# A change to a kernel

A Trainium2 kernel in Tile for eight cores. Each change is traced through the code before it is run; then its result is given, and at the end why.

## The inputs

From the reference program:

~~~python
D_MODEL = 1024
BATCH = 1
SEQ = 512
DEPTH = 1
GRID_W = 64
DILATED_GROUPS = ((128, 1), (512, 4), (2048, 16))
N_GROUPS_A = len(DILATED_GROUPS)
HEADS_PER_GROUP_A = 8
HEAD_DIM_A = 64
N_HEADS_A = N_GROUPS_A * HEADS_PER_GROUP_A
GROUP_WIDTH_A = HEADS_PER_GROUP_A * HEAD_DIM_A
A_QKV_WIDTH = 3 * N_HEADS_A * HEAD_DIM_A
BAND_BLK = 64
N_HEADS_B = 8
N_KV_B = 2
GQA_GROUP_B = N_HEADS_B // N_KV_B
HEAD_DIM_B = 128
B_Q_WIDTH = N_HEADS_B * HEAD_DIM_B
B_KV_WIDTH = N_KV_B * HEAD_DIM_B
ROPE_THETA = 10000.0
Q_BLOCK = 128
N_BRANCHES = 2
GATE_WIDTH = N_BRANCHES * D_MODEL
IN_WIDTH = A_QKV_WIDTH + B_Q_WIDTH + 2 * B_KV_WIDTH + GATE_WIDTH
N_BUCKETS = 32
MAX_DISTANCE = 1024
D_FF = 2816
EPS = 1e-6
NEG_INF = -1e30
kernel_name = 'hybrid_dilated_axial_gqa_macaron'
_drawn_inputs = setup_float32
def setup_float32(seed: int = 0) -> dict:
    key = jax.random.key(0)
    ks = jax.random.split(key, 24)
    f32 = jnp.float32
    def w(k, shape, fan_in):
        return jax.random.normal(k, shape, f32) * (fan_in ** -0.5)
    def gain(k, shape):
        return 1.0 + 0.05 * jax.random.normal(k, shape, f32)
    L, D = DEPTH, D_MODEL
    return {
        'x': jax.random.normal(ks[0], (BATCH, SEQ, D), f32),
        'ffn1_norm': gain(ks[1], (L, D)),
        'ffn1_w1': w(ks[2], (L, D, D_FF), D),
        'ffn1_w3': w(ks[3], (L, D, D_FF), D),
        'ffn1_w2': w(ks[4], (L, D_FF, D), D_FF),
        'mix_norm': gain(ks[5], (L, D)),
        'w_in': w(ks[6], (L, D, IN_WIDTH), D),
        'b_gate': 0.02 * jax.random.normal(ks[7], (L, GATE_WIDTH), f32),
        'q_norm': gain(ks[8], (L, HEAD_DIM_B)),
        'k_norm': gain(ks[9], (L, HEAD_DIM_B)),
        'rel_bias': 0.5 * jax.random.normal(ks[10], (N_BUCKETS, N_HEADS_A), f32),
        'w_branch_a': w(ks[11], (L, GROUP_WIDTH_A, D), GROUP_WIDTH_A),
        'w_branch_b': w(ks[12], (L, B_Q_WIDTH, D), B_Q_WIDTH),
        'w_out': w(ks[13], (L, D, D), D),
        'ffn2_norm': gain(ks[14], (L, D)),
        'ffn2_w1': w(ks[15], (L, D, D_FF), D),
        'ffn2_w3': w(ks[16], (L, D, D_FF), D),
        'ffn2_w2': w(ks[17], (L, D_FF, D), D_FF),
        'final_norm': gain(ks[18], (D,)),
    }
def setup_float32(seed=0):
    import zlib
    import numpy as np
    out = dict(_drawn_inputs(seed))
    spreads = {}
    factors = {'mix_norm': 7.809, 'b_gate': 8.0, 'q_norm': 8.0, 'k_norm': 8.0, 'ffn2_norm': 2.898}
    for name, (base, spread) in spreads.items():
        noise = np.random.default_rng([zlib.crc32(name.encode()), seed]).standard_normal(out[name].shape)
        drawn = base * np.exp(spread * noise) if base else spread * noise
        out[name] = __import__('jax').numpy.asarray(drawn.astype(out[name].dtype))
    for name, factor in factors.items():
        out[name] = (out[name] * factor).astype(out[name].dtype)
    return out
def setup_inputs():
    return {k: jnp.asarray(v).astype(jnp.bfloat16) for k, v in setup_float32(0).items()}
~~~

## The kernel

This version passes the check below.

~~~python
import math
import numpy as np
import ml_dtypes
import concourse.bass as bass
from concourse import mybir
BF = mybir.dt.bfloat16
F32 = mybir.dt.float32
HF = mybir.dt.float16
ALU = mybir.AluOpType
ACTF = mybir.ActivationFunctionType
AX = mybir.AxisListType
CORES = ("core_a", "core_b", "hbm")
GROUPS = [list(range(8))]
NCH = 2
EPS = 1e-6
NEG = -1e30
FT = ((0, 128), (128, 128), (256, 96))
def input_shard_spec():
    return {
        "ffn1_w1": (None, None, CORES),
        "ffn1_w3": (None, None, CORES),
        "ffn1_w2": (None, CORES, None),
        "ffn2_w1": (None, None, CORES),
        "ffn2_w3": (None, None, CORES),
        "ffn2_w2": (None, CORES, None),
        "w_branch_a": (None, None, CORES),
        "w_branch_b": (None, None, CORES),
        "w_out": (None, CORES, None),
    }
def _bucket(rel):
    n, max_exact = 16, 8
    a = np.abs(rel)
    af = np.maximum(a, 1).astype(np.float32)
    large = max_exact + (
        np.log(af / np.float32(max_exact)) / np.float32(math.log(1024 / max_exact)) * (n - max_exact)
    ).astype(np.int32)
    large = np.minimum(large, n - 1)
    return np.where(rel > 0, n, 0) + np.where(a < max_exact, a, large)
def _bias_onehot():
    d = np.arange(256) - 127
    out = np.zeros((33, 9, 256), np.float32)
    for i in range(9):
        if i < 7:
            rel = 4 * d + (i - 3)
            ok = np.abs(rel) <= 64
            b = _bucket(rel)
        elif i == 7:
            ok = np.abs(d) <= 64
            b = _bucket(d * 4)
        else:
            ok = (d % 4 == 0)
            b = _bucket((d // 4) * 16)
        for n in range(256):
            out[b[n] if ok[n] else 32, i, n] = 1.0
    return out.reshape(33, 9 * 256).astype(ml_dtypes.bfloat16)
def _rope_tables():
    pos = np.arange(512)
    tok = 4 * (pos % 128) + pos // 128
    freq = (10000.0 ** (-np.arange(32, dtype=np.float32) / 32)).astype(np.float32)
    ang = np.concatenate(
        [(tok // 64).astype(np.float32)[:, None] * freq, (tok % 64).astype(np.float32)[:, None] * freq], axis=1
    )
    c = np.repeat(np.cos(ang).T, 2, axis=0)
    s = np.repeat(np.sin(ang).T, 2, axis=0)
    t = np.stack([c, s], axis=1).reshape(128, 2, 2, 2, 8, 16)
    return t.transpose(0, 2, 1, 4, 3, 5).reshape(128, 1024).astype(np.float16)
def kernel(tc, ins, outs):
    nc = tc.nc
    pe, dve, act, pool_e, sp = nc.tensor, nc.vector, nc.scalar, nc.gpsimd, nc.sync
    out = outs[0]
    ident_np = np.eye(128, dtype=np.float32)
    swap_np = np.zeros((128, 128), np.float32)
    for i in range(64):
        swap_np[2 * i + 1, 2 * i] = -1.0
        swap_np[2 * i, 2 * i + 1] = 1.0
    c_mats = nc.inline_tensor(np.concatenate([ident_np, swap_np, ident_np[::-1]], axis=1).astype(ml_dtypes.bfloat16), name="c_mats")
    c_hot = nc.inline_tensor(_bias_onehot(), name="c_hot")
    c_rope = nc.inline_tensor(_rope_tables(), name="c_rope")
    vec_dram = nc.dram_tensor("bias_vec", [9, 256], BF)
    pid = sp.partition_id()
    import contextlib
    with contextlib.ExitStack() as st:
        W = st.enter_context(tc.sbuf_pool(name="wts", bufs=1))
        A = st.enter_context(tc.sbuf_pool(name="acts", bufs=1))
        T = st.enter_context(tc.sbuf_pool(name="tmp", bufs=2))
        PS = st.enter_context(tc.psum_pool(name="ps", bufs=4))
        PB = st.enter_context(tc.psum_pool(name="pb", bufs=2))
        def bank():
            return PS.tile([128, 512], F32, name="bank", tag="bank")
        def big():
            return PB.tile([128, 1024], F32, name="big", tag="big")
        agr = [[A.tile([128, 8, 8, 32], HF, name=f"agr{s}{c}") for c in range(NCH)] for s in range(3)]
        rsr = [[A.tile([128, 8, 256], HF, name=f"rsr{s}{c}") for c in range(NCH)] for s in range(3)]
        ob_all = [A.tile([128, 8, 256], HF, name=f"ob_all{c}") for c in range(NCH)]
        oa_all = [A.tile([64, 8, 256], HF, name=f"oa_all{c}") for c in range(NCH)]
        fin_all = [A.tile([64, 8, 512], BF, name=f"fin_all{c}") for c in range(NCH)]
        bufs = [t for l in agr[1:] + rsr for t in l] + ob_all + oa_all + fin_all
        cc = st.enter_context(
            tc.collective(replica_groups=GROUPS, shared_outs=[t[:] for t in bufs], sems=16)
        )
        sems = list(cc.sems)
        def gather(dst, src):
            s = sems.pop(0)
            inc = cc.remote_dma_broadcast_einops(dst, src, remote_sem=s, repeat="R p f -> S p R f")
            cc.wait_inc(s, inc, acquire=[dst])
            return cc.last_trigger
        def scatter(dst, src):
            s = sems.pop(0)
            inc = cc.remote_dma_broadcast_einops(dst, src, remote_sem=s, rearrange="R p S f -> S p R f")
            cc.wait_inc(s, inc, acquire=[dst])
            return cc.last_trigger
        gate = [None]
        DEP = mybir.DependencyInfo(mybir.DependencyClass.Sync, mybir.DependencyReason.DATA)
        queue = []
        def load(dst, src, eng=sp, depth=0):
            d = eng.dma_start(out=dst, in_=src)
            if gate[0] is not None:
                tc.add_manual_dep(d.ins, gate[0].ins.name, DEP, reason="load behind send")
            if depth:
                if len(queue) >= depth:
                    tc.add_manual_dep(d.ins, queue[-depth].ins.name, DEP, reason="bounded loads in flight")
                queue.append(d)
            return d
        st.enter_context(tc.manual_schedule(engines={pe.engine, dve.engine, act.engine, sp.engine}))
        st.enter_context(tc.manual_schedule(engines={pe.engine, dve.engine, act.engine, sp.engine}))
        def wtile(k, n):
            t = W.tile([128, 8, n], BF, name=f"w_{k}", tag=k.replace("ffn2", "ffn1"))
            load(t[:], ins[k][0].rearrange("(k p) c -> p k c", p=128))
            return t
        def w2tile(k):
            t = W.tile([128, 3, 1024], BF, name=f"w_{k}", tag=k.replace("ffn2", "ffn1"))
            load(t[:, 0:2, :], ins[k][0][0:256, :].rearrange("(k p) c -> p k c", p=128))
            load(t[0:96, 2, :], ins[k][0][256:352, :])
            return t
        rows0 = W.tile([8, 128], BF, name="rows0")
        load(rows0[:], ins["ffn1_norm"][0].rearrange("(k p) -> k p", p=128), act)
        rows = W.tile([24, 128], BF, name="rows")
        for i, k in enumerate(("mix_norm", "ffn2_norm", "final_norm")):
            src = ins[k][0] if k != "final_norm" else ins[k][:]
            load(rows[8 * i : 8 * i + 8, :], src.rearrange("(k p) -> k p", p=128), act)
        act.preload_act_table_set("natural_log_exp_and_others")
        SU = st.enter_context(contextlib.ExitStack())
        SU_p = SU.enter_context(tc.sbuf_pool(name="setup", bufs=1))
        xt = SU_p.tile([128, 4, 1024], BF, name="xt")
        xsrc = ins["x"][0].rearrange("(s r) d -> s r d", r=4)
        mats = W.tile([128, 384], BF, name="mats")
        ident, swap, flip = mats[:, 0:128], mats[:, 128:256], mats[:, 256:384]
        load(xt[:, 0:2, :], xsrc[:, 0:2, :])
        load(mats[:], c_mats[:, :])
        w1a = wtile("ffn1_w1", 352)
        load(xt[:, 2:4, :], xsrc[:, 2:4, :])
        w3a = wtile("ffn1_w3", 352)
        w2a = w2tile("ffn1_w2")
        x_own = SU_p.tile([64, 1024], BF, name="x_own")
        load(x_own[:], ins["x"][0, bass.ds(pid * 64, 64), :], depth=2)
        ones = W.tile([128, 128], BF, name="ones")
        dve.memset(ones[:], 1.0)
        onesm = W.tile([128, 128], BF, name="onesm")
        dve.memset(onesm[:], 1.0 / 1024)
        eps_t = W.tile([128, 2], F32, name="eps_t")
        dve.memset(eps_t[:, 0:1], EPS)
        dve.memset(eps_t[:, 1:2], 128.0 * EPS)
        def warm(n):
            ps = bank()
            for i in range(n):
                pe.matmul(ps[:, 0:128], ones[:], onesm[:], start=True, stop=True)
        warm(40)
        gt = W.tile([128, 36], F32, name="gt")
        identh = W.tile([128, 128], HF, name="identh")
        def in_norm_a(c):
            ss = SU_p.tile([128, 2], F32, name=f"ss{c}")
            junk = SU_p.tile([128, 2, 1024], BF, name="junk", tag="junk")
            act.activation(junk[:, 0, :], xt[:, 2 * c, :], ACTF.Square, accum_out=ss[:, 0:1])
            dve.scalar_tensor_tensor(
                junk[:, 1, :], xt[:, 2 * c + 1, :], 1.0, xt[:, 2 * c + 1, :], op0=ALU.mult, op1=ALU.mult, accum_out=ss[:, 1:2]
            )
            act.activation(ss[:], ss[:], ACTF.Ln, bias=eps_t[:, 0:1], scale=1.0 / 1024)
            act.activation(ss[:], ss[:], ACTF.Exp, scale=-0.5)
            dgs = []
            for r in range(2):
                dg = SU_p.tile([128, 128], HF, name=f"dgx{c}{r}")
                dve.tensor_scalar(dg[:], ident, ss[:, r : r + 1], None, op0=ALU.mult)
                dgs.append(dg)
            return dgs
        def in_norm_b(c, dgs):
            hin = agr[0][c]
            for r in range(2):
                for kh in range(2):
                    ps = bank()
                    for k in range(4):
                        kk = 4 * kh + k
                        pe.matmul(
                            ps[:, k * 128 : (k + 1) * 128], xt[:, 2 * c + r, kk * 128 : (kk + 1) * 128], dgs[r][:], start=True, stop=True
                        )
                    if kh == 0:
                        dve.tensor_tensor(
                            hin[:, :, 0:4, 16 * r : 16 * r + 16].rearrange("p R k i -> p k R i"),
                            ps[:].rearrange("p (k R i) -> p k R i", k=4, R=8),
                            gt[:, 0:4].unsqueeze(2).unsqueeze(3).to_broadcast([128, 4, 8, 16]),
                            op=ALU.mult,
                        )
                    else:
                        for k in range(4):
                            act.activation(
                                hin[:, :, 4 + k, 16 * r : 16 * r + 16],
                                ps[:, k * 128 : (k + 1) * 128].rearrange("p (R i) -> p R i", R=8),
                                ACTF.Copy, scale=gt[:, 4 + k : 5 + k],
                            )
        gps = PS.tile([128, 8], BF, name="gps", tag="bank")
        pe.transpose(gps[:], rows0[:], ident[0:8, 0:8])
        dgs0 = in_norm_a(0)
        dve.tensor_copy(gt[:, 0:8], gps[:])
        warm(14)
        in_norm_b(0, dgs0)
        warm(8)
        dgs1 = in_norm_a(1)
        dve.tensor_copy(identh[:], ident)
        xres = [A.tile([128, 8, 32], F32, name=f"xres0{c}") for c in range(NCH)]
        def own_x():
            gps1 = PS.tile([128, 24], BF, name="gps1", tag="bank")
            pe.transpose(gps1[:], rows[:], ident[0:24, 0:24])
            dve.tensor_copy(gt[:, 8:32], gps1[:])
            xps = PS.tile([128, 8, 64], BF, name="xps", tag="bank")
            for k in range(8):
                pe.transpose(xps[:, k, :], x_own[:, k * 128 : (k + 1) * 128], ident[0:64, 0:64])
            xv = xps[:].rearrange("p k (i c r) -> p c k r i", c=2, r=2)
            for c in range(NCH):
                dve.tensor_copy(xres[c][:].rearrange("p k (r i) -> p k r i", r=2), xv[:, c])
        def norm_a(xt, gi):
            sq = T.tile([128, 8, 32], BF, name="sq")
            act.activation(sq[:], xt[:], ACTF.Square)
            gx = T.tile([128, 8, 32], F32, name="gx")
            pool_e.tensor_tensor(
                gx[:], xt[:], gt[:, 8 * gi : 8 * gi + 8].unsqueeze(2).to_broadcast([128, 8, 32]), op=ALU.mult
            )
            return sq, gx
        def norm_b(part, dst):
            sq, gx = part
            ps = bank()
            for k in range(8):
                pe.matmul(ps[:, 0:32], onesm[:], sq[:, k, :], start=(k == 0), stop=(k == 7))
            rs = T.tile([128, 32], F32, name="rs")
            act.activation(rs[:], ps[:, 0:32], ACTF.Ln, bias=eps_t[:, 0:1])
            act.activation(rs[:], rs[:], ACTF.Exp, scale=-0.5)
            dve.tensor_tensor(dst, gx[:], rs[:].unsqueeze(1).to_broadcast([128, 8, 32]), op=ALU.mult)
        def norm_gather(part, s, c):
            h = A.tile([128, 8, 32], HF, name=f"h{s}{c}")
            norm_b(part, h[:])
            return gather(agr[s][c][:].rearrange("p r k i -> p r (k i)"), h[:].rearrange("p k i -> p (k i)"))
        hot = SU_p.tile([33, 9 * 256], BF, name="hot")
        load(hot[:], c_hot[:, :])
        tab = SU_p.tile([33, 4], BF, name="tab")
        dve.memset(tab[:], NEG)
        load(
            tab[0:32, 0:3],
            ins["rel_bias"][:, :].rearrange("b (g h) -> b g h", g=3)[:, :, bass.ds(pid, 1)].rearrange("b g h -> b (g h)"),
        )
        wm = W.tile([128, 8, 7 * 128], BF, name="wm")
        wv = W.tile([128, 8, 320], BF, name="wv")
        w_in = ins["w_in"][0].rearrange("(k p) c -> p k c", p=128)
        def win(dst, col, n):
            load(dst, w_in[:, :, bass.ds(col, n)], depth=2 if n > 64 else 3)
        win(wm[:, :, 384:512], pid * 128 + 4608, 128)
        win(wm[:, :, 512:640], (pid // 4) * 128 + 5632, 128)
        a_dst = {(0, 0): 0, (0, 1): 64, (1, 0): 128, (1, 1): 192, (0, 2): 256, (1, 2): 320}
        rows2 = W.tile([4, 128], BF, name="rows2")
        load(rows2[0:1, :], ins["q_norm"][:, :])
        load(rows2[1:2, :], ins["k_norm"][:, :])
        load(rows2[2:3, :], ins["b_gate"][:, bass.ds(pid * 128, 128)])
        load(rows2[3:4, :], ins["b_gate"][:, bass.ds(pid * 128 + 1024, 128)])
        rope = W.tile([128, 2, 2, 256], HF, name="rope")
        load(rope[:].rearrange("p a b n -> p (a b n)"), c_rope[:, :])
        for (qk, g), o in a_dst.items():
            win(wm[:, :, o : o + 64], pid * 64 + (qk * 1536 + g * 512), 64)
        class Ffn:
            def __init__(self, s, c, w1, w3, w2, ri):
                self.hin, self.c, self.ri = agr[s][c], c, ri
                self.w = (w1, w3, w2)
                self.ps, self.th = {}, {}
                self.u = [T.tile([128, 256], HF, name=f"u{m}") for m in range(3)]
            def up_mm(self, m, j, small=False):
                o, n = FT[m]
                if j == 0:
                    self.ps[m] = bank() if small else big()
                lo = (256 if small else 512) * j
                self.ps[m, j] = self.ps[m][0:n, lo : lo + 256]
                p_ = self.ps[m, j]
                for k in range(8):
                    pe.matmul(p_, self.w[j][:, k, o : o + n], self.hin[:, :, k, :], start=(k == 0), stop=(k == 7))
            def silu(self, m):
                self.silu_a(m)
                self.silu_b(m)
            def silu_a(self, m):
                n = FT[m][1]
                self.th[m] = T.tile([128, 256], F32, name="th")
                t = self.th[m][0:n, :]
                act.activation(t, self.ps[m, 0], ACTF.Exp, scale=-1.0)
                dve.tensor_scalar(t, t, 2.0**60, None, op0=ALU.min)
                act.activation(t, t, ACTF.Ln, bias=1.0)
                act.activation(t, t, ACTF.Exp, scale=-1.0)
            def silu_b(self, m):
                n = FT[m][1]
                t = self.th[m][0:n, :]
                dve.tensor_tensor(t, t, self.ps[m, 0], op=ALU.mult)
                dve.tensor_tensor(self.u[m][0:n, :], t, self.ps[m, 1], op=ALU.mult)
            def up(self, m, mid=None, small=False):
                self.up_mm(m, 0, small)
                if mid:
                    mid()
                self.up_mm(m, 1, small)
                self.silu(m)
            def down_a(self, split=False, wide=False):
                self.ys = A.tile([128, 8, 8, 32], HF, name=f"ys{self.c}", tag=f"ys{self.c}")
                if wide:
                    self.yps = [big(), big(), bank(), bank()]
                else:
                    self.yps = [bank() for _ in range(4)]
                for ms in ((0,), (1,)) if split else ((0, 1),):
                    for f2 in range(4):
                        self.mm(f2, ms)
            def mm(self, f2, ms):
                for j in range(2):
                    f = 2 * f2 + j
                    for m in ms:
                        o, n = FT[m]
                        pe.matmul(
                            self.yps[f2][:, j * 256 : (j + 1) * 256], self.w[2][0:n, m, f * 128 : (f + 1) * 128], self.u[m][0:n, :],
                            start=(m == 0 and j == 0), stop=(m == 2 and j == 1),
                        )
            def down_b(self):
                for f2 in range(4):
                    self.mm(f2, (2,))
                    evac_y(self.ys, self.yps[f2], f2, 0.5)
                return scatter(rsr[self.ri][self.c][:], self.ys[:].rearrange("p r f i -> p r (f i)"))
        def evac_y(ys, ps, f2, scale):
            dst = ys[:, :, 2 * f2 : 2 * f2 + 2, :].rearrange("p r f i -> p f r i")
            src = ps[:, 0:512].rearrange("p (f r i) -> p f r i", f=2, r=8)
            if f2 % 2 == 1:
                act.activation(dst, src, ACTF.Copy, scale=scale)
            else:
                dve.tensor_scalar(dst, src, scale, None, op0=ALU.mult)
        def reduce(ri, c, xold):
            ps = bank()
            for r in range(8):
                pe.matmul(ps[:, 0:256], ident, rsr[ri][c][:, r, :], start=(r == 0), stop=(r == 7))
            xn = A.tile([128, 8, 32], F32, name=f"xres{ri + 1}{c}")
            dve.tensor_tensor(
                xn[:].rearrange("p k i -> p (k i)"), ps[:, 0:256], xold[:].rearrange("p k i -> p (k i)"), op=ALU.add
            )
            return xn
        xs = [xres, [None, None], [None, None]]
        parts = {}
        def chain_a(ri, c):
            xn = reduce(ri, c, xs[ri][c])
            if ri < 2:
                xs[ri + 1][c] = xn
            parts[c] = norm_a(xn, ri + 1)
        def chain_b(ri, c):
            gate[0] = norm_gather(parts[c], ri + 1, c)
        vt = SU_p.tile([128, 18], BF, name="vt")
        def setup_a():
            ps = bank()
            for i in range(9):
                g = max(0, i - 6)
                for h in range(2):
                    j = 2 * i + h
                    pe.matmul(ps[:, j : j + 1], hot[:, j * 128 : (j + 1) * 128], tab[:, g : g + 1], start=True, stop=True)
            dve.tensor_copy(vt[:], ps[:, 0:18])
        def setup_b():
            vps = PS.tile([128, 128], BF, name="vps", tag="bank")
            pe.transpose(vps[0:18, :], vt[:], ident)
            vec_sb = SU_p.tile([18, 128], BF, name="vec_sb")
            dve.tensor_copy(vec_sb[:], vps[0:18, :])
            sp.dma_start(out=vec_dram[:, :].rearrange("a (h n) -> (a h) n", h=2), in_=vec_sb[:])
        f10 = Ffn(0, 0, w1a, w3a, w2a, 0)
        f11 = Ffn(0, 1, w1a, w3a, w2a, 0)
        f10.up_mm(0, 0)
        f10.up_mm(1, 0)
        f10.up_mm(0, 1)
        f10.silu(0)
        f10.up_mm(1, 1)
        f10.silu(1)
        in_norm_b(1, dgs1)
        f10.up(2)
        f10.down_a()
        f11.up_mm(0, 0)
        gate[0] = f10.down_b()
        f11.up_mm(0, 1)
        f11.silu(0)
        own_x()
        setup_a()
        for g in range(3):
            win(wv[:, :, g * 64 : g * 64 + 64], pid * 64 + (3072 + g * 512), 64)
        win(wv[:, :, 192:320], (pid // 4) * 128 + 5888, 128)
        q0p = A.tile([128, 512], HF, name="q0p")
        q1p = A.tile([128, 512], HF, name="q1p")
        q2p = A.tile([128, 512], HF, name="q2p")
        k01 = A.tile([128, 512], HF, name="k01")
        k2p = A.tile([128, 512], HF, name="k2p")
        pool_e.memset(q0p[64:128, :], 0.0)
        pool_e.memset(q1p[0:64, :], 0.0)
        pool_e.memset(q2p[64:128, :], 0.0)
        pool_e.memset(k2p[64:128, :], 0.0)
        qb = A.tile([128, 512], HF, name="qb")
        kb = A.tile([128, 512], HF, name="kb")
        gg = [A.tile([128, 2, 256], F32, name=f"gg{c}") for c in range(NCH)]
        vs = [A.tile([128, 320], HF, name=f"vs{r}") for r in range(4)]
        f11.up(1, lambda: chain_a(0, 0))
        setup_b()
        f11.up(2, lambda: chain_b(0, 0))
        f11.down_a()
        gate[0] = f11.down_b()
        SU.close()
        T1 = st.enter_context(tc.sbuf_pool(name="tmp1", bufs=1, reuse_waits="tile"))
        bias = W.tile([128, 9, 128], BF, name="bias")
        va = vec_dram[:, :]
        toep = bass.AP(tensor=va.tensor, offset=0, ap=[[1, 128], [256, 9], [1, 128]])
        load(bias[:], toep)
        gps2 = PS.tile([128, 64], BF, name="gps2", tag="bank")
        pe.transpose(gps2[:, 0:4], rows2[:], ident[0:4, 0:4])
        dve.tensor_copy(gt[:, 32:36], gps2[:, 0:4])
        bgh = W.tile([128, 2], F32, name="bgh")
        dve.tensor_scalar(bgh[:], gt[:, 34:36], -1.0, None, op0=ALU.mult)
        def perm_out(t, c, lo=0, hi=128):
            return t[lo:hi, 256 * c : 256 * c + 256].rearrange("p (r R i) -> p R r i", r=2, R=8)
        def arr(ps, j, lo=0, hi=128):
            return ps[lo:hi, j * 256 : (j + 1) * 256].rearrange("p (R r i) -> p R r i", r=2, R=8)
        def copy_perm(eng, dst, c, ps, j, lo, hi, plo, phi, scale=None):
            d, s_ = perm_out(dst, c, lo, hi), arr(ps, j, plo, phi)
            if eng is act:
                act.activation(d, s_, ACTF.Copy, scale=1.0 if scale is None else scale)
            elif scale is None:
                dve.tensor_copy(d, s_)
            else:
                dve.tensor_scalar(d, s_, scale, None, op0=ALU.mult)
        def proj(ps, j, hin, mt):
            for k in range(8):
                pe.matmul(
                    ps[:, j * 256 : (j + 1) * 256], wm[:, k, mt * 128 : (mt + 1) * 128], hin[:, :, k, :],
                    start=(k == 0), stop=(k == 7),
                )
        def mix_proj(c, hook_a=None, hook_b=None):
            hin = agr[1][c]
            hps = []
            for r in range(2):
                hp = T.tile([128, 8, 128], HF, name="hp")
                pool_e.tensor_copy(
                    hp[:].rearrange("p k (R i) -> p k R i", R=8),
                    hin[:, :, :, 16 * r : 16 * r + 16].rearrange("p R k i -> p k R i"),
                )
                hps.append(hp)
            ps = bank()
            proj(ps, 0, hin, 3)
            proj(ps, 1, hin, 4)
            sq = T1.tile([128, 512], BF, name="sqb")
            act.activation(sq[:], ps[:], ACTF.Square)
            qg = T1.tile([128, 512], HF, name="qg")
            dve.tensor_scalar(qg[:, 0:256], ps[:, 0:256], gt[:, 32:33], None, op0=ALU.mult)
            dve.tensor_scalar(qg[:, 256:512], ps[:, 256:512], gt[:, 33:34], None, op0=ALU.mult)
            psa = bank()
            proj(psa, 0, hin, 0)
            if hook_a:
                hook_a()
            proj(psa, 1, hin, 1)
            ms = bank()
            pe.matmul(ms[:], ones[:], sq[:], start=True, stop=True)
            rot = bank()
            pe.matmul(rot[:], swap, qg[:], start=True, stop=True)
            if hook_b:
                hook_b()
            rs = T1.tile([128, 512], F32, name="rsb")
            act.activation(rs[:, 0:256], ms[:, 0:256], ACTF.Ln, bias=eps_t[:, 1:2])
            act.activation(rs[:, 256:512], ms[:, 256:512], ACTF.Ln, bias=eps_t[:, 0:1], scale=1.0 / 128)
            rs2 = T1.tile([128, 512], HF, name="rsb2")
            act.activation(rs2[:], rs[:], ACTF.Exp, scale=-0.5)
            t1 = T1.tile([128, 2, 256], HF, name="t1")
            t2 = T1.tile([128, 2, 256], HF, name="t2b")
            dve.tensor_tensor(
                t1[:], qg[:].rearrange("p (j n) -> p j n", j=2), rope[:, c, 0, :].unsqueeze(1).to_broadcast([128, 2, 256]),
                op=ALU.mult,
            )
            dve.tensor_tensor(
                t2[:], rot[:].rearrange("p (j n) -> p j n", j=2), rope[:, c, 1, :].unsqueeze(1).to_broadcast([128, 2, 256]),
                op=ALU.mult,
            )
            t3 = T1.tile([128, 512], HF, name="t3")
            dve.tensor_tensor(t3[:], t1[:].rearrange("p j n -> p (j n)"), t2[:].rearrange("p j n -> p (j n)"), op=ALU.add)
            for j, dst in enumerate((qb, kb)):
                dve.tensor_tensor(perm_out(dst, c), arr(t3, j), arr(rs2, j), op=ALU.mult)
            copy_perm(act, q0p, c, psa, 0, 0, 64, 0, 64, 0.125)
            copy_perm(act, q1p, c, psa, 0, 64, 128, 64, 128, 0.125)
            copy_perm(dve, k01, c, psa, 1, 0, 128, 0, 128)
            ps = bank()
            proj(ps, 0, hin, 2)
            copy_perm(act, q2p, c, ps, 0, 0, 64, 0, 64, 0.125)
            copy_perm(dve, k2p, c, ps, 0, 0, 64, 64, 128)
            for r in range(2):
                ps = bank()
                for k in range(8):
                    pe.matmul(ps[:, 0:320], hps[r][:, k, :], wv[:, k, :], start=(k == 0), stop=(k == 7))
                act.activation(vs[2 * c + r][:], ps[:, 0:320], ACTF.Copy)
        def gate_mm(c, j):
            ps = bank()
            proj(ps, 0, agr[1][c], 5 + j)
            gps_[c, j] = ps
        gps_ = {}
        def gate_ex(c, j):
            d = gg[c][:, j, :].rearrange("p (r R i) -> p R r i", r=2, R=8)
            act.activation(d, arr(gps_[c, j], 0), ACTF.Exp, scale=-1.0, bias=bgh[:, j : j + 1])
        def gate_fin(c):
            g = gg[c]
            dve.tensor_scalar(g[:], g[:], 2.0**60, None, op0=ALU.min)
            act.activation(g[:], g[:], ACTF.Ln, bias=1.0)
            act.activation(g[:], g[:], ACTF.Exp, scale=-1.0)
        mix_proj(0, lambda: chain_a(0, 1), lambda: chain_b(0, 1))
        win(wm[:, :, 640:768], pid * 128 + 6144, 128)
        win(wm[:, :, 768:896], pid * 128 + 7168, 128)
        wba = W.tile([64, 8, 128], BF, name="wba")
        load(wba[:], ins["w_branch_a"][0].rearrange("(k p) c -> p k c", p=64))
        wbb = wtile("w_branch_b", 128)
        wout = W.tile([128, 1024], BF, name="wout")
        load(wout[:], ins["w_out"][0])
        w1b, w3b = wtile("ffn2_w1", 352), wtile("ffn2_w3", 352)
        w2b = w2tile("ffn2_w2")
        mix_proj(1)
        def st_max(ps, n):
            nm = T.tile([128, 1], F32, name="nm", bufs=4)
            dve.tensor_reduce(nm[:], ps[:, 0:n], axis=AX.X, op=ALU.max, negate=True)
            return nm
        def st_x(ps, nm, n):
            p = T.tile([128, 768], HF, name="p")
            sm = T.tile([128, 1], F32, name="sm", bufs=4)
            act.activation(p[:, 0:n], ps[:, 0:n], ACTF.Exp, bias=nm[:], accum_out=sm[:])
            return p, sm
        def st_d(sm):
            dve.reciprocal(sm[:], sm[:])
            dg = T.tile([128, 128], HF, name="dg")
            dve.tensor_scalar(dg[:], ident, sm[:], None, op0=ALU.mult)
            return dg
        def st_p(p, dg, n):
            pts = []
            for lo in range(0, n, 512):
                pt = bank()
                for b in range(min(512, n - lo) // 128):
                    pe.matmul(
                        pt[:, b * 128 : (b + 1) * 128], p[:, lo + b * 128 : lo + (b + 1) * 128], dg[:], start=True, stop=True
                    )
                pts.append(pt)
            return pts
        def st_ev(pt, n, first, pts=None):
            if first:
                pts = T.tile([128, 768], HF, name="pts")
                act.activation(pts[:, 0:512], pt[0][:], ACTF.Copy)
            elif n == 768:
                dve.tensor_copy(pts[:, 512:768], pt[1][:, 0:256])
            return pts
        ob = A.tile([128, 512], HF, name="ob")
        oa = A.tile([64, 512], HF, name="oa")
        def s_b(t):
            qs = slice(t * 128, (t + 1) * 128)
            ps = big()
            pe.matmul(ps[:, 0:512], qb[:, qs], kb[:], start=True, stop=True)
            return ps
        def s_a(t):
            qs = slice(t * 128, (t + 1) * 128)
            ps = big()
            pe.matmul(ps[:, 0:512], q0p[:, qs], k01[:], start=True, stop=False)
            pe.matmul(ps[:, 0:512], flip, bias[:, 3 - t : 7 - t, :].rearrange("p a b -> p (a b)"), start=False, stop=True)
            pe.matmul(ps[:, 512:640], q1p[:, qs], k01[:, qs], start=True, stop=False)
            pe.matmul(ps[:, 512:640], flip, bias[:, 7, :], start=False, stop=True)
            pe.matmul(ps[:, 640:768], q2p[:, qs], k2p[:, qs], start=True, stop=False)
            pe.matmul(ps[:, 640:768], flip, bias[:, 8, :], start=False, stop=True)
            return ps
        def av_b(t, pts):
            qs = slice(t * 128, (t + 1) * 128)
            o_ps = bank()
            for k in range(4):
                pe.matmul(o_ps[:, 0:128], vs[k][:, 192:320], pts[:, k * 128 : (k + 1) * 128], start=(k == 0), stop=(k == 3))
            return lambda: dve.tensor_copy(ob[:, qs], o_ps[:, 0:128])
        def av_a(t, pts):
            qs = slice(t * 128, (t + 1) * 128)
            o_ps = bank()
            for b in range(6):
                v = vs[b][:, 0:64] if b < 4 else vs[t][:, (b - 3) * 64 : (b - 2) * 64]
                pe.matmul(o_ps[0:64, 0:128], v, pts[:, b * 128 : (b + 1) * 128], start=(b == 0), stop=(b == 5))
            return lambda: act.activation(oa[:, qs], o_ps[0:64, 0:128], ACTF.Copy)
        merged = {}
        br_ps = {}
        def branch_mm(c):
            br_ps[c] = []
            for w, o_all in ((wbb, ob_all), (wba, oa_all)):
                ps = bank()
                for r in range(8):
                    pe.matmul(ps[:, 0:256], w[:, r, :], o_all[c][:, r, :], start=(r == 0), stop=(r == 7))
                br_ps[c].append(ps)
        def branch_a(c):
            branch_mm(c)
            branch_mul(c)
        def branch_mul(c):
            mm = T.tile([128, 2, 256], HF, name="mm")
            for j, ps in zip((1, 0), br_ps[c]):
                dve.tensor_tensor(mm[:, j, :], gg[c][:, j, :], ps[:, 0:256], op=ALU.mult)
            mg = T.tile([128, 256], HF, name="mg")
            dve.tensor_tensor(
                mg[:].rearrange("p (R r i) -> p r R i", r=2, R=8),
                mm[:, 0, :].rearrange("p (r R i) -> p r R i", r=2, R=8),
                mm[:, 1, :].rearrange("p (r R i) -> p r R i", r=2, R=8),
                op=ALU.add,
            )
            merged[c] = mg
        def branch_b(c):
            mg = merged[c]
            ys = A.tile([128, 8, 8, 32], HF, name=f"ys{c}", tag=f"ys{c}")
            for f2 in range(4):
                ps = bank()
                for j in range(2):
                    f = 2 * f2 + j
                    pe.matmul(
                        ps[:, j * 256 : (j + 1) * 256], wout[:, f * 128 : (f + 1) * 128], mg[:], start=True, stop=True
                    )
                evac_y(ys, ps, f2, 1.0)
            scatter(rsr[1][c][:], ys[:].rearrange("p r f i -> p r (f i)"))
        ja = [(s_a, av_a, 768, t) for t in range(4)]
        jb = [(s_b, av_b, 512, t) for t in range(4)]
        jobs = [ja[0], jb[0], jb[1], ja[1], jb[2], jb[3], ja[2], ja[3]]
        n_j = len(jobs)
        gates_at = {
            0: lambda: (gate_mm(0, 0), gate_mm(0, 1)),
            1: lambda: gate_ex(0, 0),
            2: lambda: (gate_ex(0, 1), warm(4)),
            3: lambda: warm(4),
            4: lambda: (warm(4), gate_fin(0)),
            5: lambda: warm(4),
            6: lambda: warm(4),
            7: lambda: branch_mm(0),
        }
        done = {}
        sps, sx, spp, spt = {}, {}, {}, {}
        sps[0] = jobs[0][0](jobs[0][3])
        oev = {}
        for i in range(n_j + 3):
            if i + 1 < n_j:
                sps[i + 1] = jobs[i + 1][0](jobs[i + 1][3])
            if i < n_j:
                nm = st_max(sps[i], jobs[i][2])
                sx[i] = st_x(sps.pop(i), nm, jobs[i][2])
            if 0 <= i - 3 < n_j:
                oev.pop(i - 3)()
                n, t = jobs[i - 3][2:]
                c, cs = t // 2, slice(256 * (t // 2), 256 * (t // 2) + 256)
                done[n, c] = done.get((n, c), 0) + 1
                if done[n, c] == 2:
                    gather(oa_all[c][:], oa[:, cs]) if n == 768 else gather(ob_all[c][:], ob[:, cs])
            if 0 <= i - 2 < n_j:
                st_ev(spp[i - 2], jobs[i - 2][2], False, spt[i - 2])
            if 0 <= i - 1 < n_j:
                p, sm = sx.pop(i - 1)
                spp[i - 1] = st_p(p, st_d(sm), jobs[i - 1][2])
                spt[i - 1] = st_ev(spp[i - 1], jobs[i - 1][2], True)
            if i == n_j:
                branch_mul(0)
                branch_b(0)
            if 0 <= i - 2 < n_j:
                _, av_f, n, t = jobs[i - 2]
                oev[i - 2] = av_f(t, spt.pop(i - 2))
            if i in gates_at:
                gates_at[i]()
        warm(24)
        chain_a(1, 0)
        gate_mm(1, 0)
        chain_b(1, 0)
        gate_ex(1, 0)
        gate_mm(1, 1)
        gate_ex(1, 1)
        gate_fin(1)
        branch_a(1)
        zt = [A.tile([128, 8, 32], HF, name=f"z{c}") for c in range(NCH)]
        def final_a(c):
            norm_b(parts[c], zt[c][:])
        def final_b(c):
            z = zt[c]
            zps = PS.tile([64, 512], HF, name="zps", tag="bank")
            for k in range(8):
                h = k // 4
                pe.transpose(zps[32 * h : 32 * h + 32, (k % 4) * 128 : (k % 4 + 1) * 128], z[:, k, :], identh[:])
            fin = A.tile([64, 512], BF, name=f"fin{c}")
            dve.tensor_copy(fin[:, 0:256], zps[:, 0:256])
            act.activation(fin[:, 256:512], zps[:, 256:512], ACTF.Copy)
            gather(fin_all[c][:], fin[:])
            dst = out[0].rearrange("(R i r) d -> r i R d", R=8, r=4)
            for h in range(2):
                for r in range(2):
                    (sp, act if c else sp)[r].dma_start(
                        out=dst[2 * c + r, :, :, 512 * h : 512 * h + 512],
                        in_=fin_all[c][32 * h + 16 * r : 32 * h + 16 * r + 16],
                    )
        f20 = Ffn(2, 0, w1b, w3b, w2b, 2)
        f21 = Ffn(2, 1, w1b, w3b, w2b, 2)
        f20.up_mm(0, 0)
        branch_b(1)
        f20.up_mm(0, 1)
        f20.silu(0)
        f20.up_mm(1, 0)
        f20.up_mm(1, 1)
        f20.silu_a(1)
        chain_a(1, 1)
        f20.up_mm(2, 0)
        f20.silu_b(1)
        chain_b(1, 1)
        f20.up_mm(2, 1)
        f20.silu(2)
        f20.down_a(True)
        f21.up_mm(0, 0)
        f20.down_b()
        f21.up_mm(0, 1)
        f21.silu(0)
        f21.up(1)
        f21.up(2, small=True)
        chain_a(2, 0)
        f21.down_a(wide=True)
        f21.down_b()
        final_a(0)
        final_b(0)
        warm(10)
        chain_a(2, 1)
        warm(8)
        final_a(1)
        warm(8)
        final_b(1)
~~~

## The check

Each version is built for the chip and then run in the instruction-level simulator with its race detector on. The run must end, and the outputs must be finite and agree with the reference within bounds. A version can fail by a data race, a semaphore race, a deadlock, NaN or inf, wrong values, a read of memory that it has not written, or a refusal by the build. The simulator fills memory that was never written with NaN and refuses most reads of bytes that still belong to an earlier tile. Tile gives a tile its slot at its first write; tiles of one tag take their slots in the order in which the code first writes them, while other ready work may be reordered; a deadlock over slots is found when the kernel is built.

## Change 1, to the kernel above

~~~diff
--- before.py
+++ after.py
@@ -381,8 +381,8 @@
         f10.up_mm(1, 1)
         f10.silu(1)
         in_norm_b(1, dgs1)
-        f10.up(2)
-        f10.down_a()
+        f10.up(2, small=True)
+        f10.down_a(wide=True)
         f11.up_mm(0, 0)
         gate[0] = f10.down_b()
         f11.up_mm(0, 1)
@@ -407,8 +407,8 @@
         vs = [A.tile([128, 320], HF, name=f"vs{r}") for r in range(4)]
         f11.up(1, lambda: chain_a(0, 0))
         setup_b()
-        f11.up(2, lambda: chain_b(0, 0))
-        f11.down_a()
+        f11.up(2, lambda: chain_b(0, 0), small=True)
+        f11.down_a(wide=True)
         gate[0] = f11.down_b()
         SU.close()
         T1 = st.enter_context(tc.sbuf_pool(name="tmp1", bufs=1, reuse_waits="tile"))
~~~

### Trace

1. Hunks, in diff order.
 - Hunk 1a: `f10.up(2, small=True)` moves the m=2 up-projection of f10 from a `big()` tile (pool `pb`, `bufs=2`) to a `bank()` tile (pool `ps`, `bufs=4`), with columns 0:256 and 256:512 in one bank.
 - Hunk 1b: `f10.down_a(wide=True)` makes `self.yps = [big(), big(), bank(), bank()]` in place of four banks.
 - Hunk 2a: `f11.up(2, lambda: chain_b(0, 0), small=True)` does the same as 1a, with `mid` between the halves.
 - Hunk 2b: `f11.down_a(wide=True)` does the same as 1b.
 - Semaphores, DMAs, SBUF tags and shapes are unaltered.

2. Hunk 1a, values. `lo = (256 if small else 512) * j` gives 0 and 256, and each half is `[0:96, lo:lo+256]`, 1 KiB of the 2 KiB bank. Does the j=1 start destroy the j=0 sum? The j=0 group is already finished at k=7. The Trainium skill's PSUM page says `first_mm` clears bits and not data, so columns 0:256 keep their values until `silu` reads both halves. This closes, and it holds for hunk 2a too, because `chain_b(0, 0)` uses its own bank through `norm_b`.

3. Hunk 1b, accumulation. For f2=0, `mm(0,(0,1))` issues j=0,m=0 with start, then j=0,m=1, j=1,m=0 and j=1,m=1 without it. Is j=1,m=0 an accumulation onto stale data? The start cleared the whole bank, and columns 256:512 have not been written since, so it overwrites. In a `big()` tile columns 0:512 are exactly its first bank, and `evac_y` reads `ps[:, 0:512]`. Values and operands are legal.

4. Bank slots around f10. `in_norm_b(1, dgs1)` writes four banks, each read by DVE or ACT work already issued. Then come one bank for m=2, and yps[2] and yps[3]. At most three of these new tiles are live out of 4, and the m=2 tile is released by `silu(2)`, which precedes `down_a` in code. No trouble there.

5. Big slots, first trips. `f10.up_mm(0, 0)` takes slot 0 and `f10.up_mm(1, 0)` takes slot 1. `silu(0)` and `silu(1)` read them for the last time, and both are issued before `f10.down_a`. `up(2)` now takes none. So yps[0] waits for `silu_b(0)` and takes slot 0, and yps[1] waits for `silu_b(1)` and takes slot 1. Both waits look backward in code, so both are met. After `down_a`, both `pb` slots hold unfinished down sums.

6. The next code line is `f11.up_mm(0, 0)`. With `small=False`, j=0 executes `self.ps[m] = bank() if small else big()`, a fifth big tile. Which slot can it have? It needs slot 0, released only after the last reader of f10's yps[0]. That reader is `evac_y(self.ys, self.yps[f2], f2, 0.5)` at f2=0 in `f10.down_b()`, which follows `self.mm(f2, (2,))`. The call `gate[0] = f10.down_b()` stands after `f11.up_mm(0, 0)`.

7. Could the down matmuls run first? Their operands w2 and `u[2]` do not depend on f11, so only the PE order matters. The code enters `tc.manual_schedule(engines={pe.engine, dve.engine, act.engine, sp.engine})`, which places the PE under a manual, code-written order. The Trainium skill's TensorE page also says that MATMULs start and complete in program order, with only LDWEIGHTS pulled ahead. So the chain is: `f11.up_mm(0, 0)` waits for slot 0; slot 0 waits for `evac_y` at f2=0; that waits for `f10.mm(0,(2,))`; that stands behind `f11.up_mm(0, 0)` on the PE. Slot 1 is no escape, as its `evac_y` at f2=1 stands behind `f10.mm(1,(2,))`, later still. The cycle closes.

8. Comparison inside the code. `f21.down_a(wide=True)` is followed at once by `f21.down_b()`, with no `big()` between. `f20.down_a(True)` is split, not wide, so the interposed `f21.up_mm(0, 0)` finds a big slot there. The changed f10 combines wide sums with an interposed `big()`, which neither of those does.

9. Hunk 2b. `f11.down_a(wide=True)` is followed directly by `f11.down_b()`. Its two bigs follow `silu(0)` and `silu(1)` of f11, both earlier in code. Its banks are the m=2 tile, the `norm_b` tile and two for yps, which is within 4 with earlier readers ahead. This place would close by itself.

10. Weighing. The accumulation and the layout hold. The slot cycle at `f11.up_mm(0, 0)` does not depend on timing, since both `pb` slots are held by tiles whose final matmuls sit behind it. It is met while the kernel is built, before any data moves. The only softness is if the PE were free to hoist f10's m=2 matmuls, which `manual_schedule` speaks against. The forecast is a deadlock over slots.

Verdict before the run: it deadlocks (chance of passing: 5 in 100).

### Result

The version deadlocked.

~~~text
concourse.bass_interp.DeadlockException: Deadlock detected!
Tile big_442 (needed by I-443, InstMatmult from kernel.py::289) is waiting for a slot of tag 'big' (without tag= or offset=, a tile's tag is its name) of pool 'pb' (bufs=2); all of that tag's slots are held by big_422, big_423.
If the tiles on a line above must be live at the same time, raise bufs= for their tag or give some of them another tag.
Core 0, ins I-444, InstMatmult from kernel.py::289 deadlocked waiting for instruction I-443, InstMatmult from kernel.py::289 to start in instruction I-444
Core 0, ins I-445, InstMatmult from kernel.py::289 deadlocked waiting for instruction I-444, InstMatmult from kernel.py::289 to start in instruction I-445
Core 0, ins I-451, InstMatmult from kernel.py::326 deadlocked waiting for instruction I-450, InstMatmult from kernel.py::289 to start in instruction I-451
Core 0, ins I-452, InstMatmult from kernel.py::326 deadlocked waiting for instruction I-451, InstMatmult from kernel.py::326 to start in instruction I-452
Core 0, ins I-453, InstTensorScalarPtr from kernel.py::341 deadlocked waiting for instruction I-451, InstMatmult from kernels/ti
~~~

## Trying a fix

Step 7 found this cycle: big_442, for I-443, is f11's m=0 tile; big_422 and big_423 are f10's yps[0] and yps[1]; I-451 is f10's m=2 matmul behind I-450. The m=0 tile must avoid `pb`; both its halves go to one bank, keeping the wide sums.

~~~diff
--- before.py
+++ after.py
@@ -384,7 +384,7 @@
         f10.up(2, small=True)
         f10.down_a(wide=True)
-        f11.up_mm(0, 0)
+        f11.up_mm(0, 0, small=True)
         gate[0] = f10.down_b()
-        f11.up_mm(0, 1)
+        f11.up_mm(0, 1, small=True)
         f11.silu(0)
         own_x()
~~~

The `ps` pool then holds f10's yps[2], yps[3] and f11's m=0 tile, three of four; `silu(2)` of f10 has been issued. Both halves fit at columns 0:256 and 256:512, and the second start spares the first half's data. `f11.up(1)` takes its big tile after `down_b`. The risk is a later bank shortage, but `own_x` follows `f11.silu(0)`, and f11's wide sums are followed directly by `down_b`. Chance of passing: 93 in 100.

The patched version passed the check.

The run confirms that the small m=0 tile of f11 fits beside f10's wide sums, with every line of the change kept; the patched version was not run on a chip. The patch cures the fault by removing the request for a third live big tile. It gives up f11's separate banks for the two m=0 halves and one free `ps` slot during f10's down sums. The hunks passed together.

## Why change 1 failed

A tile waits for a free slot of its own tag, and the wait can end only if, for some slot of that tag, the holder's last access does not itself stand behind the waiting instruction. The message states the first half; the code order kept by `manual_schedule` decides the second.

Before the change `f10.down_a()` took its sums from `ps`, so f10's big tiles ended with `silu(1)` and `silu(2)`, ahead of f11's request.

On a chip. The build stops while the instructions are being ordered, so no program exists and nothing reaches a chip.

The trace in hindsight. The forecast of a deadlock was right. Steps 5 to 7 decided it, and they hold. The reservation in step 10 about hoisted matmuls is settled by the message, which keeps f10's m=2 matmul behind f11's.

The patched version keeps all four changed lines, so its pass agrees with steps 2 to 4 on the small tiles and f10's wide sums, and with step 9 on f11's.

To carry over. When an accumulator moves to another tag, list every request for that tag between its first and last matmul; under a code-ordered PE, a matmul's request cannot be met if every slot is freed only after PE work that stands later in the code.
